# Feed-forward block: seven-product block multiplication for the second matmul of chunks 1, 3 and 5, with reordered product and weight schedules

A Trainium2 kernel in Tile, reviewed for correctness before it was run.

## The reference

~~~python
import math
import jax, jax.numpy as jnp
from jax import lax
import numpy as np
D_MODEL = 1024
BATCH = 1
SEQ = 512
DEPTH = 2
N_EVEN = (DEPTH + 1) // 2
N_ODD = DEPTH // 2
A_CHUNK = 128
A_GROUPS = 4
A_WIDTH = D_MODEL // 2
A_GROUP_DIM = A_WIDTH // A_GROUPS
B_HEADS = 8
B_NOPE = 64
B_ROPE = 32
B_VDIM = 64
B_Q_RANK = 384
B_KV_RANK = 256
B_BLOCK = 128
B_WIDTH = B_HEADS * B_VDIM
ROPE_THETA = 10000.0
EVEN_IN = 2 * A_WIDTH + B_Q_RANK + B_KV_RANK + B_ROPE
C_HEADS = 4
C_DK = D_MODEL // 2 // C_HEADS
C_DV = D_MODEL // C_HEADS
C_GATE_RANK = 16
C_GATE_TAU = 16.0
C_CHUNK = 64
ODD_IN = 2 * C_HEADS * C_DK + 2 * C_HEADS * C_DV + C_GATE_RANK
D_FF = 4 * D_MODEL
ALPHA = (2.0 * DEPTH) ** 0.25
BETA = (8.0 * DEPTH) ** -0.25
LN_EPS = 1e-5
kernel_name = "hybrid_gmlp_mla_gla_deepnorm"
def layer_norm(x, g, b):
    xf = x.astype(jnp.float32)
    mu = xf.mean(-1, keepdims=True)
    var = jnp.square(xf - mu).mean(-1, keepdims=True)
    return ((xf - mu) * lax.rsqrt(var + LN_EPS) * g + b).astype(x.dtype)
def rms_norm(x, g):
    xf = x.astype(jnp.float32)
    ms = jnp.square(xf).mean(-1, keepdims=True)
    return (xf * lax.rsqrt(ms + LN_EPS) * g).astype(x.dtype)
def rope(x, positions):
    half = x.shape[-1] // 2
    inv = ROPE_THETA ** (-jnp.arange(half, dtype=jnp.float32) / half)
    ang = positions.astype(jnp.float32)[..., None] * inv
    ang = ang.reshape(ang.shape[:2] + (1,) * (x.ndim - 3) + (half,))
    cos, sin = jnp.cos(ang), jnp.sin(ang)
    xf = x.astype(jnp.float32)
    x1, x2 = xf[..., :half], xf[..., half:]
    return jnp.concatenate([x1 * cos - x2 * sin, x2 * cos + x1 * sin], -1).astype(x.dtype)
def chunk_gmlp(u, v, w_s, b_s, g_v, bias_v):
    bn, s, _ = u.shape
    nc = s // A_CHUNK
    v = v.reshape(bn, nc, A_CHUNK, A_GROUPS, A_GROUP_DIM)
    v = layer_norm(v, g_v, bias_v)
    causal = jnp.tril(jnp.ones((A_CHUNK, A_CHUNK), dtype=bool))
    w = jnp.where(causal[None], w_s, 0.0)
    mixed = jnp.einsum('gts,bcsgd->bctgd', w, v) + b_s.T[None, None, :, :, None]
    return (u.reshape(mixed.shape) * mixed).reshape(bn, s, A_WIDTH)
def mla(c_q, c_kv, k_r, positions, g_q, g_kv, w_uq, w_ukv):
    bn, s, _ = c_q.shape
    q = (rms_norm(c_q, g_q) @ w_uq).reshape(bn, s, B_HEADS, B_NOPE + B_ROPE)
    kv = (rms_norm(c_kv, g_kv) @ w_ukv).reshape(bn, s, B_HEADS, B_NOPE + B_VDIM)
    q = jnp.concatenate([q[..., :B_NOPE], rope(q[..., B_NOPE:], positions)], -1)
    k_r = rope(k_r, positions)
    k = jnp.concatenate([kv[..., :B_NOPE],
                         jnp.broadcast_to(k_r[:, :, None, :], (bn, s, B_HEADS, B_ROPE))], -1)
    v = kv[..., B_NOPE:]
    scale = (B_NOPE + B_ROPE) ** -0.5
    nq = s // B_BLOCK
    qb = q.reshape(bn, nq, B_BLOCK, B_HEADS, B_NOPE + B_ROPE).transpose(1, 0, 2, 3, 4)
    kpos = jnp.arange(s)
    def block(args):
        qi, i = args
        sc = jnp.einsum('bqhd,bkhd->bhqk', qi, k, preferred_element_type=jnp.float32) * scale
        qpos = i * B_BLOCK + jnp.arange(B_BLOCK)
        sc = jnp.where(kpos[None, :] <= qpos[:, None], sc, -jnp.inf)
        p = jax.nn.softmax(sc, axis=-1)
        return jnp.einsum('bhqk,bkhd->bqhd', p.astype(v.dtype), v)
    o = lax.map(block, (qb, jnp.arange(nq)))
    return o.transpose(1, 0, 2, 3, 4).reshape(bn, s, B_WIDTH)
def gla(q, k, v, log_a):
    bn, s = q.shape[:2]
    nc = s // C_CHUNK
    def to_chunks(t):
        return t.reshape(bn, nc, C_CHUNK, C_HEADS, -1).transpose(1, 0, 3, 2, 4).astype(jnp.float32)
    qc, kc, vc, gc = to_chunks(q * C_DK ** -0.5), to_chunks(k), to_chunks(v), to_chunks(log_a)
    causal = jnp.tril(jnp.ones((C_CHUNK, C_CHUNK), dtype=bool))
    def step(state, xs):
        qi, ki, vi, gi = xs
        b = jnp.cumsum(gi, axis=2)
        o_inter = jnp.einsum('bhld,bhde->bhle', qi * jnp.exp(b), state)
        diff = b[:, :, :, None, :] - b[:, :, None, :, :]
        decay = jnp.exp(jnp.where(causal[:, :, None], diff, -jnp.inf))
        attn = jnp.einsum('bhtsd,bhsd->bhts', qi[:, :, :, None, :] * decay, ki)
        o = o_inter + jnp.einsum('bhts,bhse->bhte', attn, vi)
        b_last = b[:, :, -1:, :]
        state = (jnp.exp(b_last[:, :, 0, :])[..., None] * state
                 + jnp.einsum('bhsd,bhse->bhde', ki * jnp.exp(b_last - b), vi))
        return state, o
    state0 = jnp.zeros((bn, C_HEADS, C_DK, C_DV), jnp.float32)
    _, o = lax.scan(step, state0, (qc, kc, vc, gc))
    return o.transpose(1, 0, 3, 2, 4).reshape(bn, s, C_HEADS, C_DV)
def sqrelu_mlp(x, w1, w2):
    return jnp.square(jax.nn.relu(x @ w1)) @ w2
def setup_inputs(seed: int = 0) -> dict:
    key = jax.random.key(seed)
    ks = jax.random.split(key, 26)
    def nrm(k, shape, scale):
        return jax.random.normal(k, shape, jnp.float32) * scale
    def gain(k, shape):
        return 1.0 + nrm(k, shape, 0.02)
    d = D_MODEL
    return {
        "x": nrm(ks[0], (BATCH, SEQ, d), 1.0),
        "positions": jnp.broadcast_to(jnp.arange(SEQ, dtype=jnp.int32), (BATCH, SEQ)),
        "ln1_g": gain(ks[1], (DEPTH, d)),
        "ln1_b": nrm(ks[2], (DEPTH, d), 0.02),
        "ln2_g": gain(ks[3], (DEPTH, d)),
        "ln2_b": nrm(ks[4], (DEPTH, d), 0.02),
        "w_in_even": nrm(ks[5], (N_EVEN, d, EVEN_IN), d ** -0.5),
        "a_w_s": nrm(ks[6], (N_EVEN, A_GROUPS, A_CHUNK, A_CHUNK), A_CHUNK ** -0.5),
        "a_b_s": 1.0 + nrm(ks[7], (N_EVEN, A_GROUPS, A_CHUNK), 0.1),
        "a_ln_g": gain(ks[8], (N_EVEN, A_GROUPS, A_GROUP_DIM)),
        "a_ln_b": nrm(ks[9], (N_EVEN, A_GROUPS, A_GROUP_DIM), 0.02),
        "b_q_norm": gain(ks[10], (N_EVEN, B_Q_RANK)),
        "b_kv_norm": gain(ks[11], (N_EVEN, B_KV_RANK)),
        "b_w_uq": nrm(ks[12], (N_EVEN, B_Q_RANK, B_HEADS * (B_NOPE + B_ROPE)), B_Q_RANK ** -0.5),
        "b_w_ukv": nrm(ks[13], (N_EVEN, B_KV_RANK, B_HEADS * (B_NOPE + B_VDIM)), B_KV_RANK ** -0.5),
        "w_out_even": nrm(ks[14], (N_EVEN, A_WIDTH + B_WIDTH, d), BETA * (A_WIDTH + B_WIDTH) ** -0.5),
        "w_in_odd": nrm(ks[15], (N_ODD, d, ODD_IN), d ** -0.5),
        "c_w_gate": nrm(ks[16], (N_ODD, C_GATE_RANK, C_HEADS * C_DK), C_GATE_RANK ** -0.5),
        "c_b_gate": nrm(ks[17], (N_ODD, C_HEADS * C_DK), 0.1),
        "c_ln_g": gain(ks[18], (N_ODD, C_DV)),
        "c_ln_b": nrm(ks[19], (N_ODD, C_DV), 0.02),
        "w_out_odd": nrm(ks[20], (N_ODD, C_HEADS * C_DV, d), BETA * (C_HEADS * C_DV) ** -0.5),
        "w_ff1": nrm(ks[21], (DEPTH, d, D_FF), d ** -0.5),
        "w_ff2": nrm(ks[22], (DEPTH, D_FF, d), BETA * D_FF ** -0.5),
    }
def reference(x, positions, ln1_g, ln1_b, ln2_g, ln2_b,
              w_in_even, a_w_s, a_b_s, a_ln_g, a_ln_b,
              b_q_norm, b_kv_norm, b_w_uq, b_w_ukv, w_out_even,
              w_in_odd, c_w_gate, c_b_gate, c_ln_g, c_ln_b, w_out_odd,
              w_ff1, w_ff2):
    bn, s, _ = x.shape
    for layer in range(DEPTH):
        j = layer // 2
        if layer % 2 == 0:
            z = x @ w_in_even[j]
            o1 = A_WIDTH
            o2 = o1 + A_WIDTH
            o3 = o2 + B_Q_RANK
            o4 = o3 + B_KV_RANK
            u = jax.nn.gelu(z[..., :o1])
            vv = jax.nn.gelu(z[..., o1:o2])
            y_a = chunk_gmlp(u, vv, a_w_s[j], a_b_s[j], a_ln_g[j], a_ln_b[j])
            y_b = mla(z[..., o2:o3], z[..., o3:o4], z[..., o4:], positions,
                      b_q_norm[j], b_kv_norm[j], b_w_uq[j], b_w_ukv[j])
            y = jnp.concatenate([y_a, y_b], -1) @ w_out_even[j]
        else:
            z = x @ w_in_odd[j]
            hk, hv = C_HEADS * C_DK, C_HEADS * C_DV
            q = z[..., :hk].reshape(bn, s, C_HEADS, C_DK)
            k = z[..., hk:2 * hk].reshape(bn, s, C_HEADS, C_DK)
            v = z[..., 2 * hk:2 * hk + hv].reshape(bn, s, C_HEADS, C_DV)
            g = z[..., 2 * hk + hv:2 * hk + 2 * hv]
            zg = z[..., 2 * hk + 2 * hv:]
            logits = (zg @ c_w_gate[j] + c_b_gate[j]).astype(jnp.float32)
            log_a = (jax.nn.log_sigmoid(logits) / C_GATE_TAU).reshape(bn, s, C_HEADS, C_DK)
            o = gla(q, k, v, log_a)
            o = layer_norm(o, c_ln_g[j], c_ln_b[j]).astype(x.dtype).reshape(bn, s, hv)
            y = (o * jax.nn.silu(g)) @ w_out_odd[j]
        x = layer_norm(ALPHA * x + y, ln1_g[layer], ln1_b[layer])
        x = layer_norm(ALPHA * x + sqrelu_mlp(x, w_ff1[layer], w_ff2[layer]), ln2_g[layer], ln2_b[layer])
    return x
_drawn_inputs = setup_inputs
def setup_inputs(seed=0):
    import zlib
    import numpy as np
    out = dict(_drawn_inputs(seed))
    spreads = {}
    factors = {'a_b_s': 3.214,
     'a_ln_g': 34.892,
     'a_ln_b': 31.459,
     'b_q_norm': 8.0,
     'b_kv_norm': 8.0,
     'c_b_gate': 6.236,
     'c_ln_g': 26.301,
     'c_ln_b': 25.96}
    for name, (base, spread) in spreads.items():
        noise = np.random.default_rng([zlib.crc32(name.encode()), seed]).standard_normal(out[name].shape)
        drawn = base * np.exp(spread * noise) if base else spread * noise
        out[name] = __import__('jax').numpy.asarray(drawn.astype(out[name].dtype))
    for name, factor in factors.items():
        out[name] = (out[name] * factor).astype(out[name].dtype)
    return out
~~~

## The kernel before

This version passed the check below.

Parts that the change does not touch are left out, as marked.

~~~python
import itertools
import math
from collections import deque
from contextlib import ExitStack
import numpy as np
import concourse.bass as bass
import concourse.tile as tile
from concourse import mybir
from concourse._compat import with_exitstack
F32 = mybir.dt.float32
F32R = mybir.dt.float32r
I32 = mybir.dt.int32
U8 = mybir.dt.uint8
AF = mybir.ActivationFunctionType
ALU = mybir.AluOpType
P = 128
D = 1024
S = 512
NT = S // P
KD = D // P
DFF = 4 * D
DEPTH = 2
ALPHA = (2.0 * DEPTH) ** 0.25
LN_EPS = 1e-5
A_WIDTH = 512
A_GROUPS = 4
B_HEADS, B_NOPE, B_ROPE, B_VDIM = 8, 64, 32, 64
B_QK = B_NOPE + B_ROPE
B_Q_RANK, B_KV_RANK = 384, 256
ROPE_THETA = 10000.0
HALF = B_ROPE // 2
C_HEADS, C_DK, C_DV = 4, 128, 256
C_GATE_RANK = 16
C_GATE_TAU = 16.0
WIDE, NARROW = (64, 32, 16), (8, 4, 2, 1)
NEG = -1.0e30
MAGIC_RSQRT = float(0x5F3759DF)
MAGIC_ROUND = 1.5 * 2.0**23
WG = 1024
# ... lines 40 to 48 left out
class Fill:
# ... lines 50 to 74 left out
    def drain(self):
        while self.q:
            self._step()
        self.owed = self.left = 0.0
@with_exitstack
def trunk(ctx: ExitStack, tc: tile.TileContext, a: dict, out: bass.AP):
    nc = tc.nc
    ctx.enter_context(tc.manual_schedule(engines={mybir.EngineType.PE}))
    const = ctx.enter_context(tc.tile_pool(name="const", bufs=1))
    wp = ctx.enter_context(tc.tile_pool(name="wp", bufs=8))
    sm = ctx.enter_context(tc.tile_pool(name="sm", bufs=6))
    ps = ctx.enter_context(tc.tile_pool(name="ps", bufs=1, space=bass.MemoryType.PSUM))
    XH = const.tile([P, KD, S], F32R, name="XH")
    XL = const.tile([P, KD, S], F32R, name="XL")
    XN = const.tile([P, NT, D], F32, name="XN")
    LG = const.tile([P, D], F32, name="LG")
    LB = const.tile([P, D], F32, name="LB")
    ident = const.tile([P, P], F32, name="ident")
    EPS = const.tile([P, 1], F32, name="EPS")
    nc.vector.memset(EPS, LN_EPS)
    BANKS = {"mm": 3, "sc": 2, "o": 1, "tp": 2}
    cycle = itertools.cycle(["mm", "sc", "mm", "sc", "mm", "o"])
    def bank(name, tag=None):
        tag = tag or next(cycle)
        return ps.tile([P, 512], F32, tag=tag, name=name, bufs=BANKS[tag])
    def granule(src, kb, cols, pool=wp, raw=None):
        n = kb * cols
        if raw is None:
            raw = wp.tile([P, WG], F32, tag="raw", name="raw", bufs=3)
        hi = pool.tile([P, WG], F32R, tag="whi", name="whi")
        lo = pool.tile([P, WG], F32R, tag="wlo", name="wlo")
        nc.sync.dma_start(raw[:, :n].rearrange("p (k c) -> p k c", k=kb), src.rearrange("(k p) c -> p k c", p=P))
        nc.scalar.copy(hi[:, :n], raw[:, :n])
        nc.vector.tensor_tensor(lo[:, :n], raw[:, :n], hi[:, :n].bitcast(F32), ALU.subtract)
        v = lambda x: x[:, :n].rearrange("p (k c) -> p k c", k=kb)
        return v(hi), v(lo)
    def weave(a, b, n):
        live = True
        while live:
            live = False
            for g, m in ((b, 1), (a, n)):
                for _ in range(m):
                    c = next(g, None)
                    if c is None:
                        break
                    live = True
                    yield c
    def granules(w, r0, rows, kb, cols, pool=wp):
        return [granule(w[r:r + kb * P, cols], kb, cols.stop - cols.start, pool) for r in range(r0, r0 + rows, kb * P)]
    def mm3(acc, lh, ll, rh, rl, first, last):
        nc.tensor.matmul(acc, lh, rh, start=first, stop=False)
        nc.tensor.matmul(acc, lh, rl, start=False, stop=False)
        nc.tensor.matmul(acc, ll, rh, start=False, stop=last)
    def split(hi, lo, src):
        nc.scalar.copy(hi, src)
        nc.vector.tensor_tensor(lo, src, hi.bitcast(F32), ALU.subtract)
    def rsqrt_(var, n, eps=LN_EPS):
        v = sm.tile([P, n], F32, tag=f"nv{n}", name="nv")
        w = sm.tile([P, n], F32, tag=f"nw{n}", name="nw")
        y = sm.tile([P, n], F32, tag=f"ny{n}", name="ny")
        t = sm.tile([P, n], F32, tag=f"nt{n}", name="nt")
# ... lines 136 to 138 left out
        for _ in range(3):
            if n == 1:
                nc.vector.tensor_scalar(t, y, y, w, ALU.mult, ALU.mult)
            else:
                nc.vector.tensor_tensor(t, y, y, ALU.mult)
                nc.vector.tensor_tensor(t, t, w, ALU.mult)
            nc.vector.scalar_tensor_tensor(y, t, 1.5, y, ALU.add, ALU.mult)
        return y
    def tb(t):
        return slice(t * P, (t + 1) * P)
    def to_xT(src, k0, nk, t):
        for k in range(0, nk, 4):
            m = min(4, nk - k)
            pt = bank("xt", "tp")
            for j in range(m):
                nc.tensor.transpose(pt[:, j * P:(j + 1) * P], src[:, (k + j) * P:(k + j + 1) * P], ident)
            split(XH[:, k0 + k:k0 + k + m, tb(t)], XL[:, k0 + k:k0 + k + m, tb(t)],
                  pt[:, :m * P].rearrange("p (k c) -> p k c", k=m))
    def load_ln(g, b):
        nc.sync.dma_start(LG, g.partition_broadcast(P))
        nc.sync.dma_start(LB, b.partition_broadcast(P))
    def new_stats():
        return [sm.tile([P, 2, 6], F32, tag="st", name="st", bufs=8) for _ in range(NT)]
    def add_cols(t, cols, acc, first, stats=()):
        x = XN[:, t, cols]
        nc.vector.scalar_tensor_tensor(x, x, ALPHA if first else 1.0, acc, ALU.mult, ALU.add)
        n = (cols.stop - cols.start) // max(1, len(stats))
        for i, st in enumerate(stats):
            nc.vector.bn_stats(st, x[:, i * n:(i + 1) * n])
    def add_half(t, n, acc, first, stats):
        add_cols(t, slice(n * 512, (n + 1) * 512), acc, first, [stats[t][:, n]] if stats else ())
    def ln_block(t, stats):
        x = XN[:, t, :]
        mv = sm.tile([P, 2], F32, tag="mv", name="mv")
        nc.vector.bn_aggr(mv, stats)
        nc.vector.scalar_tensor_tensor(x, x, mv[:, 0:1], LG, ALU.subtract, ALU.mult)
        rs = rsqrt_(mv[:, 1:2], 1)
        nc.vector.scalar_tensor_tensor(x, x, rs, LB, ALU.mult, ALU.add)
    def ln_store(t, stats):
        x = XN[:, t, :]
        mv = sm.tile([P, 2], F32, tag="mv", name="mv")
        nc.vector.bn_aggr(mv, stats)
        ls = sm.tile([P, 8], F32, tag="mv", name="ls")
# ... lines 182 to 184 left out
        for c in (slice(0, 512), slice(512, D)):
            nc.vector.scalar_tensor_tensor(x[:, c], x[:, c], mv[:, 0:1], LG[:, c], ALU.subtract, ALU.mult)
        nc.vector.reciprocal(y, q)
        nc.vector.tensor_scalar(z, y, y, w, ALU.mult, ALU.mult)
        nc.vector.scalar_tensor_tensor(rs, z, 1.5, y, ALU.add, ALU.mult)
        for c in (slice(0, 512), slice(512, D)):
            nc.vector.scalar_tensor_tensor(x[:, c], x[:, c], rs, LB[:, c], ALU.mult, ALU.add)
            nc.sync.dma_start(out[tb(t), c], x[:, c])
    def norms(mm, stats, bt=None):
        for t in range(NT):
# ... lines 195 to 197 left out
            if t > 0:
                (bt or block_T)(t - 1)
            mm(t, 1, 6, KD)
            ln_block(t, stats[t])
            yield
    def block_T(t):
        to_xT(XN[:, t, :], 0, KD, t)
    def act_stat(acc, lh, ll, g, per, ks, last):
        for k in ks:
            wh, wl = g[k // per]
            mm3(acc, lh[k], ll[k], wh[:, k % per], wl[:, k % per], k == 0, k == last)
    def in_order():
        return tc.manual_schedule(engines={mybir.EngineType.DVE})
    def xblk(t):
        return [XH[:, k, tb(t)] for k in range(KD)], [XL[:, k, tb(t)] for k in range(KD)]
    HALF_S, HK_, GF = S // 2, KD // 2, 2 * P
    PRODUCTS = {"P1": ("A11", "B11"), "P2": ("A12", "B21"), "p3": ("s4", "B22"), "p4": ("A22", "t4"),
                "p5": ("s1", "t1"), "p6": ("s2", "t2"), "p7": ("s3", "t3")}
    ff_T = {}
    def ff(layer, hp, fp, xp, out_proj, prefetch):
        w1, w2 = a["w_ff1"][layer], a["w_ff2"][layer]
        NG = DFF // 2 // GF
        lo_t, hi_t = slice(0, HALF_S), slice(HALF_S, S)
        lo_k, hi_k = slice(0, HK_), slice(HK_, KD)
        ops = {"A11": (XH[:, lo_k, lo_t], XL[:, lo_k, lo_t]), "A12": (XH[:, hi_k, lo_t], XL[:, hi_k, lo_t]),
               "A22": (XH[:, hi_k, hi_t], XL[:, hi_k, hi_t]), "s1": (XH[:, lo_k, hi_t], XL[:, lo_k, hi_t])}
        xr, kept = {}, []
        ops["A21"] = ops["s1"]
        def operand(n, t, src, which=(0, 1)):
            h, l = (z[:, :, (t % 2) * P:(t % 2 + 1) * P] for z in ops[n])
            src = src.rearrange("p (k c) -> p k c", k=HK_)
            if 0 in which:
                nc.scalar.copy(h, src)
            if 1 in which:
                nc.vector.tensor_tensor(l, src, h.bitcast(F32), ALU.subtract)
        def x_T(t):
            if t < 2:
                xs = [fp.tile([P, S], F32, tag="x", name="xr", bufs=4) for _ in range(2)]
            else:
                if t == 2:
                    kept.append(xp.tile([P, 2, 2, S], F32, tag="xk", name="xr2"))
                xs = [kept[0][:, t - 2, h] for h in range(2)]
            for h in range(2):
                pt = bank("xt", "tp")
                for j in range(HK_):
                    nc.tensor.transpose(pt[:, tb(j)], XN[:, t, (h * HK_ + j) * P:(h * HK_ + j + 1) * P], ident)
                xr[t, h] = xs[h]
                nc.scalar.copy(xs[h], pt)
                operand(f"A{1 + t // 2}{1 + h}", t, xs[h], (0, 1) if t < 2 else (0,))
        def x_lo(t):
            for h in range(2):
                operand(f"A{1 + t // 2}{1 + h}", t, xr[t, h], (1,))
        def x_sums():
            SUMS = (("s1", (2, 1), (2, 0), (2, 0)), ("s3", (0, 0), (2, 0), (0, 0)), ("s2", (0, 0), (2, 1), (2, 1)),
                    ("s4", (2, 1), (0, 1), (0, 1)))
            at = {}
            for n, x, y, to in (SUMS[1], SUMS[0], *SUMS[2:]):
                for t in range(2):
                    i, j, k = (xr[z[0] + t, z[1]] for z in (x, y, to))
                    at[n, t] = k
                    nc.vector.tensor_tensor(k, i, j, ALU.add if n == "s2" else ALU.subtract)
                if n in ("s1", "s4"):
                    yield
            for n in ("s1", "s3", "s2", "s4"):
                if n != "s1":
                    ops[n] = (xp.tile([P, HK_, HALF_S], F32R, tag=n + "h", name="sh"),
                              xp.tile([P, HK_, HALF_S], F32R, tag=n + "l", name="sl"))
# ... lines 265 to 267 left out
                yield
        ff_T["now"] = x_T
        w1v = lambda i, j, g: w1[i * 512:(i + 1) * 512, j * 2048 + g * GF:j * 2048 + (g + 1) * GF].rearrange(
            "(k p) c -> p k c", p=P)
        raws, got_w, kept2 = {}, {}, {}
        BLOCK = {"B11": (0, 0), "B12": (0, 1), "B22": (1, 1), "B21": (1, 0)}
        SUM = {"t1": ("B11", "B12"), "t3": ("B12", "B22"), "t2": ("t1", "B22"), "t4": ("t2", "B21")}
        def load1(g, n):
            for m in (n,) if g == 0 else {"B11": ("B11", "B12"), "B21": ("B21",), "t1": ("B22",)}.get(n, ()):
                if g == 0 and m != "B22":
                    raw = wp.tile([P, WG], F32, tag="raw", name="raw", bufs=3)
                elif g == 0 or m in ("B11", "B12"):
                    raw = xp.tile([P, WG], F32, tag="cr", name="cr", bufs=2)
                else:
                    if g not in kept2:
                        kept2[g] = xp.tile([P, 2, WG], F32, tag="xk", name="cr2")
                    raw = kept2[g][:, m == "B21"]
                raws[g, m] = raw
                nc.sync.dma_start(raw.rearrange("p (k c) -> p k c", k=HK_), w1v(*BLOCK[m], g))
        def sum1(g, n):
            if n in SUM and (g, n) not in raws:
                x, y = SUM[n]
                raws[g, n] = raws[g, x]
                nc.vector.tensor_tensor(raws[g, n], raws[g, x], raws[g, y], ALU.add)
        def pair(spare=None):
            if spare is not None:
                return [xp.tile([P, WG], F32R, tag=t, name="ws", **({"bufs": 2} if t == "cr" else {})) for t in spare]
            return wp.tile([P, WG], F32R, tag="whi", name="whi"), wp.tile([P, WG], F32R, tag="wlo", name="wlo")
        EARLY = {"B11": ("s2h", "s2l"), "B21": ("s3h", "s3l"), "B12": ("s4h", "s4l")}
        LAST = [("s4h", "s4l"), ("s3h", "s3l"), ("s2h", "s2l"), ("cr", "cr")]
        def terms1(g, n):
            sum1(g, n)
            raw = raws[g, n]
            if (g, n) == (0, "B22"):
                his = [hp.tile([P, HK_, P], F32R, tag="hh", name="wh") for _ in range(2)]
                los = [hp.tile([P, HK_, P], F32R, tag="hl", name="wl") for _ in range(2)]
                for j in range(2):
                    split(his[j], los[j], raw.rearrange("p (k c) -> p k c", k=HK_)[:, :, tb(j)])
            else:
                hi, lo = pair(EARLY[n] if g == 0 else None)
                split(hi, lo, raw)
                his, los = ([z.rearrange("p (k c) -> p k c", k=HK_)[:, :, tb(j)] for j in range(2)] for z in (hi, lo))
            got_w[g, n] = his, los
        def load2(c, n, half):
            r = half * 2048 + c * GF
            raw = wp.tile([P, WG], F32, tag="raw", name="raw", bufs=3)
            nc.sync.dma_start(raw.rearrange("p (k c) -> p k c", k=2),
                              w2[r:r + GF, n * 512:(n + 1) * 512].rearrange("(k p) c -> p k c", p=P))
            raws["w2", c, n, half] = raw
        def terms2(c, n, half):
            raw = raws.pop(("w2", c, n, half))
            hi, lo = pair(LAST[(c - NG + 2) * 2 + half] if c >= NG - 2 and n == 1 else None)
            split(hi, lo, raw)
            v = lambda x: x.rearrange("p (k c) -> p k c", k=2)
            got_w["w2", c, n, half] = v(hi), v(lo)
        hq = {}
        turns = itertools.cycle("xq")
        def scratch(g):
            return fp.tile([P, S], F32, name="r", **({"tag": "x", "bufs": 4} if g and next(turns) == "x" else {"tag": "q"}))
        def relu2(g, i, j, src, into=None):
            hh = hp.tile([P, 2, HALF_S], F32R, tag="hh", name="hh")
            hl = hp.tile([P, 2, HALF_S], F32R, tag="hl", name="hl")
            r = into if into is not None else scratch(g)
            f = lambda z: z.rearrange("p j t -> p (j t)")
            nc.scalar.activation(r, src, AF.Relu)
            nc.scalar.activation(r, r, AF.Square)
            nc.scalar.copy(f(hh), r)
            late.append(lambda: nc.vector.tensor_tensor(f(hl), r, f(hh).bitcast(F32), ALU.subtract))
            hq[g][i, j] = hh, hl
        late = []
        def flush():
            while late:
                late.pop(0)()
        banks, state = {}, {}
        RELEASED = {"P1": "a", "P2": "a", "p3": "c", "p4": "d", "p5": "e", "p6": "b", "p7": "d"}
        def mul(acc, op, w, first):
            xh, xl = ops[op]
            his, los = w
            for j in range(2):
                d = acc[:, j * HALF_S:(j + 1) * HALF_S]
                for k in range(HK_):
                    for i, (l, r) in enumerate(((his[j][:, k], xh[:, k]), (his[j][:, k], xl[:, k]), (los[j][:, k], xh[:, k]))):
                        nc.tensor.matmul(d, l, r, start=first and j == k == i == 0, stop=j == 1 and k == HK_ - 1 and i == 2,
                                         skip_group_check=True)
        def plain(i, j, k):
            hq.setdefault(0, {})
            if k == 0:
                banks[0, i, j] = bank("f1")
            mul(banks[0, i, j], f"A{i + 1}{k + 1}", got_w[0, f"B{k + 1}{j + 1}"], k == 0)
            if k == 1:
                relu2(0, i, j, banks[0, i, j])
        def product(g, n):
            first = (g, RELEASED[n]) not in banks
            if first:
                banks[g, RELEASED[n]] = bank("f1")
            acc = banks[g, RELEASED[n]]
            op, w = PRODUCTS[n]
            mul(acc, op, got_w.pop((g, w)), first)
            done = state.setdefault(g, set())
            done.add(n)
            V = LG[:, g % 2 * 512:(g % 2 + 1) * 512]
            X = LB[:, g % 2 * 512:(g % 2 + 1) * 512]
            bk = lambda z: banks[g, z]
            hq.setdefault(g, {})
            def step(name, needs, fn):
                if name not in done and needs <= done:
                    done.add(name)
                    fn()
            def c22():
                r = scratch(g)
                nc.vector.tensor_tensor(r, X, bk("d"), ALU.subtract)
                relu2(g, 1, 1, r, r)
            def c12():
                nc.vector.tensor_tensor(bk("c"), X, bk("c"), ALU.subtract)
                relu2(g, 0, 1, bk("c"))
            def c21():
                nc.vector.tensor_tensor(bk("d"), bk("d"), V, ALU.subtract)
                relu2(g, 1, 0, bk("d"))
            step("p1s", {"P1"}, lambda: nc.scalar.copy(V, bk("a")))
            step("V", {"p1s", "p6"}, lambda: nc.vector.tensor_tensor(V, bk("b"), V, ALU.subtract))
            step("X", {"V", "p5"}, lambda: nc.vector.tensor_tensor(X, V, bk("e"), ALU.subtract))
            step("C11", {"P2"}, lambda: relu2(g, 0, 0, bk("a")))
            step("C22", {"X", "p7"}, c22)
            step("C12", {"X", "p3"}, c12)
            step("C21", {"V", "C22", "p4"}, c21)
        def ff2_half(c, n, t):
            acc = bank("f2")
            i, tc_ = t // 2, slice(t % 2 * P, (t % 2 + 1) * P)
            for k in range(4):
                hh, hl = hq[c][i, k // 2]
                wh, wl = got_w["w2", c, n, k // 2]
                mm3(acc, hh[:, k % 2, tc_], hl[:, k % 2, tc_], wh[:, k % 2], wl[:, k % 2], k == 0, k == 3)
            add_half(t, n, acc, c == 0, None)
        LATER = ("P1", "p5", "p7", "p6", "p3", "P2", "p4")
        slots, wseq = [], []
        def put_group(g):
            slots.extend((g, n) for n in LATER)
            wseq.extend((g, n) for n in ("B11", "t1", "t3", "t2", "B22", "B21", "t4"))
        def put_chunk(c):
            slots.extend(("w2", c, n, t) for n in range(2) for t in range(NT))
            wseq.extend(("w2", c, n, h) for n in range(2) for h in range(2))
        wseq += [(0, n) for n in ("B11", "B21", "B12", "B22")]
        put_chunk(0)
        mid = NG // 2 - 1
        for c in range(1, NG - 2):
            for g in (c,) if c < mid else (c, c + 1) if c == mid else (c + 1,):
                put_group(g)
            put_chunk(c)
        put_group(NG - 1)
        wseq += [("w2", c, n, h) for n in range(2) for c in (NG - 2, NG - 1) for h in range(2)]
        for i, w in enumerate(wseq):
            if w[0] != "w2" and w[1] == "B11" and i and wseq[i - 1][0] == "w2":
                wseq[i - 1:i + 1] = wseq[i - 1:i + 1][::-1]
        place = {w: i for i, w in enumerate(wseq)}
        at = {"load": 0, "terms": 0}
        LOADS, TERMS = 6, 6
        def upto(n, loads=None):
            while at["load"] < min(len(wseq), n + (LOADS if loads is None else loads)):
                w = wseq[at["load"]]
                at["load"] += 1
                (load2(*w[1:]) if w[0] == "w2" else load1(*w))
            while at["terms"] < min(len(wseq), n):
                w = wseq[at["terms"]]
                i = at["terms"]
                at["terms"] += 1
                if w[0] != "w2":
                    sum1(*w)
                if i + 1 < at["load"] and wseq[i + 1][1] in SUM and wseq[i + 1] != (w[0], "t1"):
                    sum1(*wseq[i + 1])
                (terms2(*w[1:]) if w[0] == "w2" else terms1(*w))
        todo = 0
        for _ in out_proj:
            todo += 1
            upto(min(todo, 4), 2)
        sums = x_sums()
        for n, (i, j, k) in enumerate(itertools.product(range(2), repeat=3)):
            upto(min(8, 4 + max(0, n - 1)))
            if n in (4, 5):
                next(sums)
            flush()
            plain(i, j, k)
            if n == 1:
# ... lines 450 to 452 left out
        for i, s in enumerate(slots):
            if s[0] == "w2":
                need = max(place["w2", s[1], s[2], 1], place["w2", s[1], s[2], 0])
                if s[1] == 0:
                    next(sums, None)
                    upto(max(need + 1, 8 + i // 2))
                else:
                    upto(min(need + 1 + TERMS, need + 1 + 2 * (s[3] + 1)))
                flush()
                ff2_half(s[1], s[2], s[3])
                continue
            upto(place[s[0], PRODUCTS[s[1]][1]] + 1 + min(TERMS, 2 + s[0]))
            flush()
            product(*s)
        upto(len(wseq))
        flush()
        load_ln(a["ln2_g"][layer], a["ln2_b"][layer])
        got = []
        ahead = iter(prefetch or ())
        def close_mm(t, n, acc, o, m, k0, k1):
            i, tc_ = t // 2, slice(t % 2 * P, (t % 2 + 1) * P)
            for k in range(k0, k1):
                c = NG - 2 + k // 4
                hh, hl = hq[c][i, k // 2 % 2]
                wh, wl = got_w["w2", c, n, k // 2 % 2]
                mm3(acc, hh[:, k % 2, tc_], hl[:, k % 2, tc_], wh[:, k % 2, o:o + m], wl[:, k % 2, o:o + m], k == 0, k == KD - 1)
        def close_final():
            for t in range(NT):
                last = t == NT - 1
                st = sm.tile([P, 4, 6], F32, tag="st", name="st", bufs=8)
                for cols in (slice(0, 512), slice(512, 768), slice(768, D)) if last else (slice(0, 512), slice(512, D)):
                    m = cols.stop - cols.start
                    acc = bank("f2")[:, :m]
                    close_mm(t, cols.start // 512, acc, cols.start % 512, m, 0, KD)
                    add_cols(t, cols, acc, False, [st[:, i] for i in range(cols.start // 256, cols.stop // 256)])
                ln_store(t, st)
        def close_blocks():
            stats, accs = new_stats(), {}
            def mm(t, n, k0, k1):
                if k0 == 0:
                    accs[n] = bank("f2")
                close_mm(t, n, accs[n], 0, 512, k0, k1)
                if k1 == KD:
                    add_half(t, n, accs[n], False, stats)
            for _ in norms(mm, stats):
                got.extend(load() for load in itertools.islice(ahead, 1))
        (close_final if layer == DEPTH - 1 else close_blocks)()
        return got
    def even_mixer(mp):
        w_in = a["w_in_even"][0]
        KT = XN[:B_QK].rearrange("p t (h s) -> p (t h) s", s=S)
        V = mp.tile([P, NT, B_HEADS, B_VDIM], F32, name="V")
        UT = mp.tile([P, 4, S], F32, name="UT")
        GQ = mp.tile([P, 640], F32, name="GQ")
        AG, AB, CM = LG[:, :A_WIDTH], LG[:, A_WIDTH:], LB[:, 512:]
        BS = GQ[:, :512].rearrange("p (g t) -> p g t", g=A_GROUPS)
        WST = mp.tile([P, A_GROUPS, P], F32, name="WST")
        POSI = mp.tile([P, NT], I32, name="POSI")
        POS = mp.tile([P, NT], F32, name="POS")
        INV = mp.tile([P, HALF], F32, name="INV")
        ANG = mp.tile([P, NT, HALF], F32, name="ANG")
        KR_ = mp.tile([P, NT, HALF], F32, name="KRD")
        SIN = mp.tile([P, NT, HALF], F32, name="SIN")
        COS = mp.tile([P, NT, HALF], F32, name="COS")
        c0 = 2 * A_WIDTH
        def load_x(t):
            for n in range(2):
                nc.sync.dma_start(XN[:, t, n * 512:(n + 1) * 512], a["x"][0, tb(t), n * 512:(n + 1) * 512])
        nc.sync.dma_start(ident, a["c_ident"])
        load_x(0)
        gkv = [granule(w_in[r:r + 2 * P, c0 + 384:c0 + 672], 2, 288, raw=UT[:, 0:2].rearrange("p f s -> p (f s)") if r == 6 * P else None)
               for r in range(0, D, 2 * P)]
        for t in range(1, NT):
            load_x(t)
        nc.sync.dma_start(GQ[:, :384], a["b_q_norm"][0].partition_broadcast(P))
        nc.sync.dma_start(GQ[:, 384:], a["b_kv_norm"][0].partition_broadcast(P))
        nc.sync.dma_start(POSI, a["positions"][0].rearrange("(t p) -> p t", p=P))
        nc.sync.dma_start(INV, a["c_inv"].partition_broadcast(P))
        def angles():
            nc.vector.tensor_copy(POS, POSI)
# ... lines 533 to 536 left out
            for c in two_pi_parts():
                nc.vector.scalar_tensor_tensor(ANG, KR_, -c, ANG, ALU.mult, ALU.add)
            nc.vector.tensor_scalar(ANG, ANG, 3.1415925, -3.1415925, ALU.min, ALU.max)
            nc.scalar.activation(SIN, ANG, AF.Sin)
            nc.scalar.activation(ANG, ANG, AF.Abs)
            nc.vector.tensor_scalar(ANG, ANG, -1.0, math.pi / 2.0, ALU.mult, ALU.add)
            nc.scalar.activation(COS, ANG, AF.Sin)
        def rope(dst, src, t, h):
# ... lines 545 to 547 left out
            m1 = mp.tile([P, 4, 2, HALF], F32, tag="m1", name="m1", bufs=2)
            m2 = mp.tile([P, 4, 2, HALF], F32, tag="m2", name="m2", bufs=2)
            bc = lambda z: z[:, t].unsqueeze(1).unsqueeze(1).broadcast_to(shp)
            nc.vector.tensor_tensor(m1[:, :h], x, bc(COS), ALU.mult)
            nc.vector.tensor_tensor(m2[:, :h], x, bc(SIN), ALU.mult)
            nc.vector.tensor_tensor(o[:, :, 0], m1[:, :h, 0], m2[:, :h, 1], ALU.subtract)
            nc.vector.tensor_tensor(o[:, :, 1], m1[:, :h, 1], m2[:, :h, 0], ALU.add)
        chs = [mp.tile([P, 5, P], F32R, tag="ch", name="ch", bufs=NT) for _ in range(NT)]
        cls = [mp.tile([P, 5, P], F32R, tag="cl", name="cl", bufs=NT) for _ in range(NT)]
        cns, krs = {}, []
        def latent(t, g, k0, nk, n):
# ... lines 559 to 561 left out
            cn = mp.tile([P, 384], F32, tag="cn", name="cn", bufs=3)
            ss = sm.tile([P, 1], F32, tag="ss", name="ss")
# ... lines 564 to 566 left out
            if k0:
                kr = mp.tile([P, 1, B_ROPE], F32, tag="kr", name="kr", bufs=NT)
                rope(kr, acc[:, r:n].unsqueeze(1), t, 1)
                krs.append(kr)
            cns[t, k0] = cn
        def latent_T(t, k0, nk):
            pt = bank("ct", "tp")
            cn = cns.pop((t, k0))
            for j in range(nk):
                nc.tensor.transpose(pt[:, j * P:(j + 1) * P], cn[:, j * P:(j + 1) * P], ident)
            split(chs[t][:, k0:k0 + nk], cls[t][:, k0:k0 + nk], pt[:, :nk * P].rearrange("p (k c) -> p k c", k=nk))
        ckv = lambda t: latent(t, gkv, 3, 2, 288)
        cq = lambda t: latent(t, gq, 0, 3, 384)
        ckv_T = lambda t: latent_T(t, 3, 2)
        cq_T = lambda t: latent_T(t, 0, 3)
        def gelu2(dst, x):
            g = mp.tile([P, S], F32, tag="gl", name="gl", bufs=2)
# ... lines 584 to 587 left out
        def u_gen(f, g):
            acc = bank("u", "mm")
            jc = slice(f % 2 * P, (f % 2 + 1) * P)
            for k in range(KD):
                wh, wl = g[k // 4]
                mm3(acc, wh[:, k % 4, jc], wl[:, k % 4, jc], XH[:, k], XL[:, k], k == 0, k == KD - 1)
                if k == KD - 1:
                    gelu2(UT[:, f], acc)
# ... lines 596 to 605 left out
        def v_norm(t, acc):
            vg = mp.tile([P, 5, P], F32, tag="ch", name="vg", bufs=NT)[:, :A_GROUPS]
            gelu2(vg.rearrange("p g d -> p (g d)"), acc)
            st = sm.tile([P, A_GROUPS, 6], F32, tag="st4", name="st4")
            mv = sm.tile([P, A_GROUPS, 2], F32, tag="mv4", name="mv4")
# ... lines 611 to 620 left out
        def mix(t):
# ... lines 622 to 624 left out
            ya = mp.tile([P, A_GROUPS, P], F32, tag="ya", name="ya", bufs=2)
# ... lines 626 to 637 left out
        def kv_gen(t):
            kn = kns[t] = mp.tile([P, B_HEADS, B_QK], F32, tag="kn", name="kn", bufs=1)
# ... lines 640 to 649 left out
        def q_gen(t):
            qn = qns[t] = mp.tile([P, B_HEADS, B_QK], F32, tag="qn", name="qn", bufs=1)
# ... lines 652 to 669 left out
        def qT_gen(t):
            qt = qts[t] = mp.tile([P, B_HEADS, P], F32, tag="qt", name="qt", bufs=3)
            yield from head_T(qt[:B_QK], qns[t])
        prs, pTs, os, dens = {}, {}, {}, {}
        def scores(t, h):
            N = (t + 1) * P
            if h == 0:
                dens[t] = sm.tile([P, B_HEADS], F32, tag="den", name="den")
            sc = bank("sc", "sc")
            nc.tensor.matmul(sc[:, :N], qts[t][:B_QK, h, :], KT[:, h, :N], start=True, stop=True)
            pr = prs[t, h] = mp.tile([P, S], F32, tag="pr", name="pr", bufs=3)
            mx = sm.tile([P, 1], F32, tag="mx", name="mx")
# ... lines 682 to 685 left out
        def probs_T(t, h):
            N = (t + 1) * P
# ... lines 688 to 691 left out
            pT = pTs[t, h] = mp.tile([P, S], F32, tag="pT", name="pT", bufs=2)
            nc.scalar.copy(pT[:, :N], pt[:, :N])
        def weighted(t, h):
# ... lines 695 to 699 left out
            if h == B_HEADS - 1:
                rec = sm.tile([P, B_HEADS], F32, tag="rec", name="rec")
                nc.vector.reciprocal(rec, dens[t])
                yb = mp.tile([P, 5 * P], F32, tag="cl", name="yb", bufs=NT)[:, :512]
# ... lines 704 to 708 left out
        idle = mp.tile([P, P], F32, tag="cn", name="idle", bufs=3)
# ... lines 710 to 743 left out
        WS = mp.tile([P, A_GROUPS, P], F32, tag="ya", name="ws", bufs=2)
# ... lines 745 to 827 left out
    def odd_mixer(mp, v0_granules):
        w_in = a["w_in_odd"][0]
        HK, HV = C_HEADS * C_DK, C_HEADS * C_DV
        V = mp.tile([P, NT, HV], F32, name="V1")
        G = mp.tile([P, NT, HV], F32, name="G1")
        R2 = 2 * C_GATE_RANK
        WGR = LG[:3 * R2, :S]
        CG, CB, RST = LB[:, :C_DV], LB[:, C_DV:2 * C_DV], LB[:, 2 * C_DV:]
        BG = mp.tile([P, C_HEADS], F32, name="BG")
        MK = mp.tile([P, 5, P], U8, name="MK")
        SC = 1.0 / C_GATE_TAU
        SLOT = 2.8
        ZB = 2
        done = set()
        def nat_gen(dst, c0, n, ts, g, gated):
            for t in ts:
# ... lines 844 to 846 left out
                for k in range(KD):
                    act_stat(acc, xh, xl, g, 2, [k], KD - 1)
                    if k == KD - 1 and gated:
                        th = mp.tile([P, S], F32, tag="e", name="th", bufs=3)
# ... lines 851 to 861 left out
        def qk_gen(h):
            kq = qks[h] = mp.tile([P, 2 * S + 2 * WIDE[0]], F32, tag="kq", name="kq", bufs=2)
# ... lines 864 to 872 left out
        def gates(wz):
            es = []
            for h in range(C_HEADS):
                lg = bank("lg", ("mm", "mm", "mm", "o")[h])
                nc.tensor.matmul(lg, wz[:, h * P:(h + 1) * P], wz[:, S:], start=True, stop=True)
                e = mp.tile([P, S], F32, tag="b", name="b", bufs=C_HEADS)
                la = mp.tile([P, S], F32, tag=("at", "qb", "kh", "at")[h], name="la", bufs=3)
# ... lines 880 to 890 left out
        def chunk_steps(h):
            kq, b = qks[h], bs[h]
            k_, q = kq[:, :S], kq[:, S:2 * S]
            at = mp.tile([P, NT, P], F32, tag="at", name="at", bufs=3)
# ... lines 895 to 898 left out
            def prepare(H):
# ... lines 900 to 902 left out
                e = mp.tile([P, S], F32, tag="e", name="e", bufs=3)
# ... lines 904 to 906 left out
                x = mp.tile([P, S], F32, tag="xl", name="xl", bufs=2)
# ... lines 908 to 938 left out
            qb = mp.tile([P, S], F32, tag="qb", name="qb", bufs=3)
            e = mp.tile([P, S], F32, tag="e", name="e", bufs=3)
# ... lines 941 to 943 left out
            ebl = sm.tile([P, NT], F32, tag="ebl", name="ebl")
            nc.scalar.activation(ebl.unsqueeze(2), bl, AF.Exp, scale=SC)
            e2 = mp.tile([P, S], F32, tag="e", name="e2", bufs=3)
# ... lines 947 to 955 left out
            kh = mp.tile([P, NT, P], F32, tag="kh", name="kh", bufs=3)
            nc.scalar.copy(kh[:, :NT - 1].rearrange("p c d -> p (c d)"), pt[:, :(NT - 1) * P])
            heads[h] = (at, qb, kh, ebl)
        def head_out(h, tag="mm"):
# ... lines 960 to 962 left out
            for c2 in range(0, NT, 2):
                op = bank("o1", tag).rearrange("p (c d) -> p c d", c=2)
                bst = sm.tile([P, 2, 6], F32, tag="bs", name="bs")
                mv = sm.tile([P, 2, 2], F32, tag="mv2", name="mv2")
                for c in (c2, c2 + 1):
                    o = op[:, c - c2]
                    sn = None
                    if c < NT - 1:
                        u = bank("su", "o")[:, :C_DV]
                        nc.tensor.matmul(u, kh[:, c], V[:, c, hv], start=True, stop=True)
                        sn = mp.tile([P, C_DV], F32, tag="state", name="state", bufs=3)
# ... lines 974 to 985 left out
                nm = sm.tile([P, 2], F32, tag="nm", name="nm")
                nc.vector.scalar_tensor_tensor(nm, mv[:, :, 0], -1.0, rs, ALU.mult, ALU.mult)
                z = mp.tile([P, 2, C_DV], F32, tag="z", name="z", bufs=ZB)
# ... lines 989 to 1009 left out
        mraw = wp.tile([P, WG], F32, tag="raw", name="mraw", bufs=3)
# ... lines 1011 to 1014 left out
        zraw = wp.tile([P, WG], F32, tag="raw", name="zraw", bufs=3)[:, :KD * C_GATE_RANK]
        zraw = zraw.rearrange("p (k c) -> p k c", k=KD)
        zw = wp.tile([P, WG], F32R, tag="whi", name="zw")[:, :3 * KD * R2]
        zw = zw.rearrange("p (k r two c) -> p k r two c", k=KD, r=3, two=2)
        wz = wp.tile([P, WG], F32R, tag="wlo", name="wz")[:3 * R2]
# ... lines 1020 to 1096 left out
    with tc.tile_pool(name="m0", bufs=1) as mp:
# ... lines 1098 to 1100 left out
    with (tc.tile_pool(name="h0", bufs=8) as hp, tc.tile_pool(name="f0", bufs=2) as fp,
          tc.tile_pool(name="x0", bufs=1) as xp, in_order()):
        v0 = ff(0, hp, fp, xp, steps, load_v0)
    with tc.tile_pool(name="m1", bufs=1) as mp:
        steps = out_proj_odd(odd_mixer(mp, v0))
    with (tc.tile_pool(name="h1", bufs=8) as hp, tc.tile_pool(name="f1", bufs=2) as fp,
          tc.tile_pool(name="x1", bufs=1) as xp, in_order()):
# ... lines 1108 to 1121 left out
_INS = ["x", "positions", "ln1_g", "ln1_b", "ln2_g", "ln2_b", "w_in_even", "a_w_s", "a_b_s", "a_ln_g", "a_ln_b",
        "b_q_norm", "b_kv_norm", "b_w_uq", "b_w_ukv", "w_out_even", "w_in_odd", "c_w_gate", "c_b_gate", "c_ln_g",
        "c_ln_b", "w_out_odd", "w_ff1", "w_ff2"]
def kernel(**inputs):
# ... lines 1126 to 1130 left out
    for name in _INS + sorted(consts):
        arr = np.ascontiguousarray(inputs[name] if name in inputs else consts[name])
        arrays[f"in_{name}"] = arr
        args[name] = nc.dram_tensor(f"in_{name}", arr.shape, mybir.dt.from_np(arr.dtype), kind="ExternalInput").ap()
    out = nc.dram_tensor("out_0", (1, S, D), F32, kind="ExternalOutput").ap()
# ... lines 1136 to 1140 left out
~~~

## The change

The first feed-forward matmul already uses a Winograd scheme with seven block products instead of eight. This change applies the same scheme to the second matmul for the hidden chunks in `SEVEN`, forming `s1`–`s4` from the squared activations and `t1`–`t4` from the `w2` blocks. The partial results are added straight into `XN`. The common term `p6 - P1` is summed over the three chunks in the free halves of `LG` and `LB` and added once at the end. Product order, weight order and the deferred low-term queue are rearranged so that each operand is ready before its product.

~~~diff
--- before.py
+++ after.py
@@ -213,8 +213,9 @@
     HALF_S, HK_, GF = S // 2, KD // 2, 2 * P
     PRODUCTS = {"P1": ("A11", "B11"), "P2": ("A12", "B21"), "p3": ("s4", "B22"), "p4": ("A22", "t4"),
                 "p5": ("s1", "t1"), "p6": ("s2", "t2"), "p7": ("s3", "t3")}
     ff_T = {}
+    SEVEN = (1, 3, 5)
     def ff(layer, hp, fp, xp, out_proj, prefetch):
         w1, w2 = a["w_ff1"][layer], a["w_ff2"][layer]
         NG = DFF // 2 // GF
         lo_t, hi_t = slice(0, HALF_S), slice(HALF_S, S)
@@ -272,8 +273,16 @@
         raws, got_w, kept2 = {}, {}, {}
         BLOCK = {"B11": (0, 0), "B12": (0, 1), "B22": (1, 1), "B21": (1, 0)}
         SUM = {"t1": ("B11", "B12"), "t3": ("B12", "B22"), "t2": ("t1", "B22"), "t4": ("t2", "B21")}
         def load1(g, n):
+            if isinstance(g, tuple):
+                for m in {"B11": ("B11", "B12"), "B21": ("B21",), "t1": ("B22",), "t2": ("B21 again",)}.get(n, ()):
+                    raw = raws[g, m] = wp.tile([P, WG], F32, tag="raw", name="raw", bufs=3)
+                    i, j = BLOCK[m[:3]]
+                    r = i * 2048 + g[1] * GF
+                    nc.sync.dma_start(raw.rearrange("p (k c) -> p k c", k=2),
+                                      w2[r:r + GF, j * 512:(j + 1) * 512].rearrange("(k p) c -> p k c", p=P))
+                return
             for m in (n,) if g == 0 else {"B11": ("B11", "B12"), "B21": ("B21",), "t1": ("B22",)}.get(n, ()):
                 if g == 0 and m != "B22":
                     raw = wp.tile([P, WG], F32, tag="raw", name="raw", bufs=3)
                 elif g == 0 or m in ("B11", "B12"):
@@ -286,8 +295,10 @@
                 nc.sync.dma_start(raw.rearrange("p (k c) -> p k c", k=HK_), w1v(*BLOCK[m], g))
         def sum1(g, n):
             if n in SUM and (g, n) not in raws:
                 x, y = SUM[n]
+                if n == "t4" and isinstance(g, tuple):
+                    y = "B21 again"
                 raws[g, n] = raws[g, x]
                 nc.vector.tensor_tensor(raws[g, n], raws[g, x], raws[g, y], ALU.add)
         def pair(spare=None):
             if spare is not None:
@@ -305,8 +316,11 @@
                     split(his[j], los[j], raw.rearrange("p (k c) -> p k c", k=HK_)[:, :, tb(j)])
             else:
                 hi, lo = pair(EARLY[n] if g == 0 else None)
                 split(hi, lo, raw)
+                if isinstance(g, tuple):
+                    got_w[g, n] = [z.rearrange("p (k c) -> p k c", k=2) for z in (hi, lo)]
+                    return
                 his, los = ([z.rearrange("p (k c) -> p k c", k=HK_)[:, :, tb(j)] for j in range(2)] for z in (hi, lo))
             got_w[g, n] = his, los
         def load2(c, n, half):
             r = half * 2048 + c * GF
@@ -322,23 +336,56 @@
             got_w["w2", c, n, half] = v(hi), v(lo)
         hq = {}
         turns = itertools.cycle("xq")
         def scratch(g):
-            return fp.tile([P, S], F32, name="r", **({"tag": "x", "bufs": 4} if g and next(turns) == "x" else {"tag": "q"}))
+            x = g in SEVEN or g and next(turns) == "x"
+            return fp.tile([P, S], F32, name="r", **({"tag": "x", "bufs": 4} if x else {"tag": "q"}))
+        f = lambda z: z.rearrange("p j t -> p (j t)")
+        def term_tiles():
+            return hp.tile([P, 2, HALF_S], F32R, tag="hh", name="hh"), hp.tile([P, 2, HALF_S], F32R, tag="hl", name="hl")
+        def h_lo(hh, hl, r):
+            nc.vector.tensor_tensor(f(hl), r, f(hh).bitcast(F32), ALU.subtract)
         def relu2(g, i, j, src, into=None):
-            hh = hp.tile([P, 2, HALF_S], F32R, tag="hh", name="hh")
-            hl = hp.tile([P, 2, HALF_S], F32R, tag="hl", name="hl")
             r = into if into is not None else scratch(g)
-            f = lambda z: z.rearrange("p j t -> p (j t)")
             nc.scalar.activation(r, src, AF.Relu)
             nc.scalar.activation(r, r, AF.Square)
+            if g in SEVEN:
+                hs[g, i, j] = r
+                if (i, j) == (1, 0):
+                    late.append(lambda: h_sums(g))
+                    return
+            hh, hl = hq[g][i, j] = term_tiles()
             nc.scalar.copy(f(hh), r)
-            late.append(lambda: nc.vector.tensor_tensor(f(hl), r, f(hh).bitcast(F32), ALU.subtract))
-            hq[g][i, j] = hh, hl
-        late = []
+            late.append(lambda: h_lo(hh, hl, r))
+        def h_sums(g):
+            a11, a21, a22 = hs[g, 0, 0], hs[g, 1, 0], hs[g, 1, 1]
+            def cast(n, r):
+                hh, hl = hq[g][n] = term_tiles()
+                nc.scalar.copy(f(hh), r)
+                return lambda: h_lo(hh, hl, r)
+            def first():
+                nc.vector.tensor_tensor(a11, a11, a21, ALU.subtract)
+                nc.vector.tensor_tensor(a21, a22, a21, ALU.subtract)
+                s1, s3 = cast("s1", a21), cast("s3", a11)
+                late.append(lambda: second(s1, s3))
+            def second(s1, s3):
+                nc.vector.tensor_tensor(a22, a11, a22, ALU.add)
+                s2 = cast("s2", a22)
+                s1()
+                s3()
+                late.append(lambda: third(s2))
+            def third(s2):
+                a12 = hs[g, 0, 1]
+                nc.vector.tensor_tensor(a12, a22, a12, ALU.subtract)
+                s4 = cast("s4", a12)
+                s2()
+                late.append(s4)
+            first()
+        late, hs = [], {}
         def flush():
-            while late:
-                late.pop(0)()
+            now, late[:] = late[:], []
+            for step in now:
+                step()
         banks, state = {}, {}
         RELEASED = {"P1": "a", "P2": "a", "p3": "c", "p4": "d", "p5": "e", "p6": "b", "p7": "d"}
         def mul(acc, op, w, first):
             xh, xl = ops[op]
@@ -364,10 +411,9 @@
             op, w = PRODUCTS[n]
             mul(acc, op, got_w.pop((g, w)), first)
             done = state.setdefault(g, set())
             done.add(n)
-            V = LG[:, g % 2 * 512:(g % 2 + 1) * 512]
-            X = LB[:, g % 2 * 512:(g % 2 + 1) * 512]
+            V, X = LG[:, :512], LB[:, :512]
             bk = lambda z: banks[g, z]
             hq.setdefault(g, {})
             def step(name, needs, fn):
                 if name not in done and needs <= done:
@@ -389,35 +435,70 @@
             step("C11", {"P2"}, lambda: relu2(g, 0, 0, bk("a")))
             step("C22", {"X", "p7"}, c22)
             step("C12", {"X", "p3"}, c12)
             step("C21", {"V", "C22", "p4"}, c21)
+        V2 = [z[:, 512:] for z in (LG, LB)]
+        TWO = {"P1": "a", "P2": "a", "p5": "d", "p3": "d", "p7": "f", "p4": "f", "p6": "b"}
+        ADDS = {"P2": (0, 0, ALU.add), "p5": (2, 1, ALU.subtract), "p7": (2, 1, ALU.subtract),
+                "p3": (0, 1, ALU.subtract), "p4": (2, 0, ALU.add)}
+        def product2(c, n):
+            g = "w", c
+            op, w = PRODUCTS[n]
+            hh, hl = hq[c][{"A11": (0, 0), "A12": (0, 1), "A22": (1, 1)}.get(op, op)]
+            wh, wl = got_w.pop((g, w))
+            first = (g, TWO[n]) not in banks
+            if first:
+                banks[g, TWO[n]] = [bank("f2") for _ in range(2)]
+            for i, acc in enumerate(banks[g, TWO[n]]):
+                for k in range(2):
+                    for m, (l, r) in enumerate(((hh, wh), (hh, wl), (hl, wh))):
+                        nc.tensor.matmul(acc, l[:, k, tb(i)], r[:, k], start=first and k == m == 0, stop=k == 1 and m == 2,
+                                         skip_group_check=True)
+            for i, acc in enumerate(banks[g, TWO[n]]):
+                if n == "P1" and c == min(SEVEN):
+                    nc.scalar.mul(V2[i], acc, -1.0)
+                elif n in ("P1", "p6"):
+                    nc.vector.tensor_tensor(V2[i], V2[i], acc, ALU.subtract if n == "P1" else ALU.add)
+                else:
+                    t, half, sign = ADDS[n]
+                    x = XN[:, t + i, half * 512:(half + 1) * 512]
+                    nc.vector.tensor_tensor(x, x, acc, sign)
+        def add_V2():
+            for t, half, sign in ((0, 1, ALU.add), (2, 1, ALU.add), (2, 0, ALU.subtract)):
+                for i in range(2):
+                    x = XN[:, t + i, half * 512:(half + 1) * 512]
+                    nc.vector.tensor_tensor(x, x, V2[i], sign)
         def ff2_half(c, n, t):
             acc = bank("f2")
             i, tc_ = t // 2, slice(t % 2 * P, (t % 2 + 1) * P)
             for k in range(4):
                 hh, hl = hq[c][i, k // 2]
                 wh, wl = got_w["w2", c, n, k // 2]
                 mm3(acc, hh[:, k % 2, tc_], hl[:, k % 2, tc_], wh[:, k % 2], wl[:, k % 2], k == 0, k == 3)
             add_half(t, n, acc, c == 0, None)
-        LATER = ("P1", "p5", "p7", "p6", "p3", "P2", "p4")
+        LATER = ("P1", "p5", "p7", "p6", "P2", "p4", "p3")
+        AGAIN = ("P1", "p5", "P2", "p7", "p6", "p3", "p4")
         slots, wseq = [], []
         def put_group(g):
             slots.extend((g, n) for n in LATER)
-            wseq.extend((g, n) for n in ("B11", "t1", "t3", "t2", "B22", "B21", "t4"))
+            wseq.extend((g, n) for n in ("B11", "t1", "t3", "t2", "B21", "t4", "B22"))
         def put_chunk(c):
-            slots.extend(("w2", c, n, t) for n in range(2) for t in range(NT))
-            wseq.extend(("w2", c, n, h) for n in range(2) for h in range(2))
+            if c in SEVEN:
+                slots.extend((("w", c), n) for n in AGAIN)
+                wseq.extend((("w", c), n) for n in ("B11", "B21", "t1", "t3", "t2", "B22", "t4"))
+            else:
+                slots.extend(("w2", c, n, t, i) for n in range(2) for i, t in enumerate((2, 3, 0, 1) if c else range(NT)))
+                wseq.extend(("w2", c, n, h) for n in range(2) for h in range(2))
         wseq += [(0, n) for n in ("B11", "B21", "B12", "B22")]
         put_chunk(0)
-        mid = NG // 2 - 1
         for c in range(1, NG - 2):
-            for g in (c,) if c < mid else (c, c + 1) if c == mid else (c + 1,):
-                put_group(g)
+            put_group(c)
             put_chunk(c)
+        put_group(NG - 2)
         put_group(NG - 1)
         wseq += [("w2", c, n, h) for n in range(2) for c in (NG - 2, NG - 1) for h in range(2)]
         for i, w in enumerate(wseq):
-            if w[0] != "w2" and w[1] == "B11" and i and wseq[i - 1][0] == "w2":
+            if w[1] == "B11" and i and not isinstance(w[0], tuple) and not isinstance(wseq[i - 1][0], int):
                 wseq[i - 1:i + 1] = wseq[i - 1:i + 1][::-1]
         place = {w: i for i, w in enumerate(wseq)}
         at = {"load": 0, "terms": 0}
         LOADS, TERMS = 6, 6
@@ -456,11 +537,18 @@
                 if s[1] == 0:
                     next(sums, None)
                     upto(max(need + 1, 8 + i // 2))
                 else:
-                    upto(min(need + 1 + TERMS, need + 1 + 2 * (s[3] + 1)))
+                    upto(min(need + 1 + TERMS, need + 1 + 2 * (s[4] + 1)))
                 flush()
                 ff2_half(s[1], s[2], s[3])
+                continue
+            if isinstance(s[0], tuple):
+                upto(place[s[0], PRODUCTS[s[1]][1]] + TERMS)
+                flush()
+                product2(s[0][1], s[1])
+                if s == (("w", max(SEVEN)), AGAIN[-1]):
+                    add_V2()
                 continue
             upto(place[s[0], PRODUCTS[s[1]][1]] + 1 + min(TERMS, 2 + s[0]))
             flush()
             product(*s)
~~~

## The check

The check is the build for the chip, then a run in the instruction-level simulator with its race detector on. The run must end, and the outputs must be finite and agree with the reference within bounds. The ways it can end:

A. it passes
B. a data race: two accesses to the same memory (SBUF, PSUM or DRAM) that nothing orders, a PSUM bank conflict among them
C. a semaphore race: a wait that different increments can meet, or an increment or clear that is not ordered with a wait and can change what the wait sees
D. deadlock or hang: instructions wait on each other for ever, whether the build finds the cycle, the simulator stops, or the run times out
E. NaN or inf turns up in an output or on the way
F. wrong values: finite, but they differ from the reference by more than the check allows
G. a read of memory that was never written or still holds another tile's data, or an access out of bounds
H. the build refuses the kernel: no space, an operand or instruction that the hardware rules do not allow, or a check of the builder such as low-precision accumulation
I. the chip stops the program with an error

## The review, before the run

**Algebra.** With s1=A22−A21, s3=A11−A21, s2=s3+A22, s4=s2−A12 and all-plus t sums, let V=p6−P1. Then:
- C11=P1+P2
- C12=V−p5−p3
- C22=V−p5−p7
- C21=p7+p4−V

`TWO` shares banks as P1+P2, p5+p3 and p7+p4. `ADDS` reads p5 and p7 alone for C22, then the sums for C12 and C21. `add_V2` uses +, +, −. All signs agree. `V2` is overwritten at `c == min(SEVEN)`, so no old gain remains. Chunk 0 applies ALPHA before any `product2`.

**In-place sums.** C21 finishes at slot p4.
- `first` runs at the flush before p3, `second` before W.P1, `third` before W.p5, and the s4 low term before W.P2.
- The low terms of A22 and A11 are flushed before their scratch is overwritten.
- A12's low term runs in the same flush as `second`, ahead of `third`.
- `AGAIN` uses s1 at slot 1, s3 at 3, s2 at 4 and s4 at 5, and each is ready by then.

**Scratch `x`, 4 slots.** A SEVEN group takes all four. The last read is at W slot 2, and the next `x` tile is first written at p6 of the following group. The `x_sums` tiles are finished within chunk 0. Safe.

**`hh`/`hl`, 8 slots.** A SEVEN chunk holds 7, and groups 6 and 7 together hold 8. Earlier holders have had their matmuls issued before. Safe.

**`raw`, 3 slots, five tiles per W.** B11, B12 and B21 fill them. B22 takes B21's slot after the B21 terms. "B21 again" takes B12's slot after the t3 terms. t4 then frees the rest. No load waits on a term that needs that load. The early `sum1` never overwrites a tile whose terms are still pending: t1 is excluded after B11, and t2 and t4 follow the terms of t1 and t2. The swap puts `(g,"B11")` between B22 and t4 of W, which keeps this order.

**`whi`/`wlo`, 8 slots.** In W slots the live counts are 6, 7, 6, 6, 6, 6, 7. This matters because `upto` precedes `flush`, and the flush supplies operands for the products. No term write therefore waits on a product that needs a later flush. Chunks 2 and 4 reach nine late in n=1, as in the old version. That waits only on the last ff2 slots, which need nothing later from VectorE.

**PSUM.** `product2` takes eight banks from a six-bank cycle. The last pair reuses the tags of bank a, which is emptied at P2. Continuing with `start=False` after a read is sound, because engine reads leave the written-bits alone (the Trainium skill, "PSUM — Partial Sum Buffer"). Every tile is one bank, and each VectorE instruction has one PSUM input.

**Least trusted: end of group 7.** p3 is now last, but at slot p4 `upto` reaches `terms2(6,1,0)`, whose `LAST` pair reuses `s4h`/`s4l`. The old s4 tile is still to be read by p3. VectorE is in order, so it stalls until TensorE finishes p3.
- p4 needs only the t4 terms and C22's read of bank d. Both come earlier.
- p3 needs the B22 terms, emitted at slot P1, and bank c. Bank c can take the slot of group 6's bank b, freed long ago.
- Neither needs `c21` or the pending low terms.

This is a stall, not a cycle.

**V and X.** They no longer alternate by group parity. Each group's reads precede the next group's writes in code, and tile tracking orders them. `load_ln` comes after `add_V2`.

**Shapes.** `hh[:, k, tb(i)]` is 128×128 and `wh[:, k]` is 128×512. `BLOCK[m[:3]]` maps "B21 again" correctly. The five-field chunk slots match `s[4]`.

**Numerics.** Three-term float32r products with a few extra additions on three of eight chunks should add little error.

Chances: A 86%, B 1%, C 1%, D 5%, E 0.5%, F 4%, G 1%, H 1%, I 0.5%.

Forecast: A

## The result

The version passed the check. It also gave the right result on a Trainium2 chip.

## Why

The kernel passed the build, the race-checked simulation and a chip run. The reasons below are read from the code. No runs with parts left out are shown, so every slip named here is not run.

**Block algebra.** Expanding V = p6 − P1 gives these results:
- V − p5 − p3 = A11·B12 + A12·B22
- V − p5 − p7 = A21·B12 + A22·B22
- p7 + p4 − V = A21·B11 + A22·B21

`ADDS` and `add_V2` use exactly these signs. Pairs a, d and f are each read in the middle of their accumulation. P1 is read for V before P2 is added to pair a. p5 is subtracted from `XN` at (2, 1) before p3 is added to the same bank, and p7 likewise before p4. By the algebra, p3 taken ahead of p5 would put p3 into C22 and leave p5 out of C12.

**In-place sums.** `now, late[:] = late[:], []` makes a step queued during one flush wait for the next. `first` runs before p3 of the group, `second` before P1 of the second matmul, and `third` before its p5. A12's low term is queued by p3, so it runs beside `second`. Only then does `third` overwrite `a12`. Under the former `while late` loop, `third` would run before p3 had set `hs[g, 0, 1]`, and building would stop on a missing key. Had `third` merely preceded A12's low term, the high and low terms of A12 would have summed to s4.

**Three `raw` slots, five tiles.** B11, B12 and B21 fill the slots, and t1, t2 and t4 reuse B11's tile. The load of B22 stands early in code and needs a slot. The B21 terms stand later, but they come before `sum1` of t3, the first VectorE work that needs B22. So the slot comes free and the load proceeds.

The second load, `"B21 again"`, is what permits this. If t4 had read the first B21 tile, that tile would be held until the t4 sum. In code order the load of B22 comes first, then the t3 sum, then the t4 sum. All three tiles would then be held beyond the t3 sum, B12's until the t3 terms, so the load would wait for a release behind that sum, while in-order VectorE stood at the t3 sum waiting for the load. That is a cycle.

**PSUM.** Each chunk in `SEVEN` asks for eight banks from a cycle of six. The order `("P1", "p5", "P2", "p7", "p6", "p3", "p4")` finishes pair a at P2, so p6 finds two banks. With P2 moved behind p6, pairs a, d and f would all be held. Matmul p6 would then wait for reads that follow later matmuls on the same queue.

**End of group 7.** At slot p4, `upto` emits `terms2(6, 1, 0)`, whose pair takes `s4h` and `s4l`. The reader of the old s4, product p3, is placed after p4. VectorE therefore waits there for p3. Product p4 needs the t4 terms and C22's read of bank d, both emitted earlier. Product p3 needs the B22 terms, emitted at slot P1, and a bank that group 6 has given back. Had the B22 terms stood behind this pair in `wseq`, VectorE and TensorE would have waited for each other.

**Operand slots.** A chunk in `SEVEN` holds seven `hh` tiles of eight, because A21 is never cast. During the slots of such a chunk the weight pairs in flight reach seven of eight; in chunks 2 and 4 the code asks for nine late in n=1, and the ninth waits for the last `ff2_half` slot.

The evidence does not settle the numerical margin under the check's bounds, nor whether the change is faster.

## On a chip

The Trainium skill's page "PSUM — Partial Sum Buffer" describes what real engine timing on shared PSUM banks and whatever bit state an earlier kernel left can do on a chip, and says a synchronised read in the middle of an accumulation is allowed. The code starts each accumulation bank with a `start` matmul, and the chip run shown was right, so for that run these points are closed.

## The review in hindsight

The forecast was right. Two steps carried it: the product-by-product check of the signs, and the count of slots against code order. The step that closed the most doubtful place was "Neither needs `c21` or the pending low terms": it placed the stalled VectorE write before p4 and p3 and showed that both products already had their operands. The treatment of `flush` was also sound, since it worked out which step lands in which flush rather than trusting that the queue is in order.

One phrase is loose. "t4 then frees the rest" is true of B11's tile and of the second B21 tile, but B22's `raw` slot is freed by B22's own terms, which come before t4. The conclusion does not change. The 5% on deadlock was a fair reserve for a change that reorders products and weight loads together.

## What to carry to other kernels

When a schedule of products is reordered, recount for each slot pool which tile is released by which later instruction, and check that an in-order engine does not need the waiting tile before it reaches that release. For a stall across two in-order engines, check that everything the other engine still needs before it ends the stall, its slots and banks included, was emitted before the stalled instruction. When operands are overwritten in place through a deferred queue, write out which step runs in which flush, with the last read of each old value beside it. For a block algorithm, expand the products once and compare every sign and every shared accumulator with the code.
